# A change to a kernel

A Trainium2 kernel in raw Bass. Each change is traced through the code before it is run; then its result is given, and at the end why.

## The inputs

From the reference program:

~~~python
D_MODEL = 1024
BATCH = 1
SEQ = 256
DEPTH = 1
ATT_HEADS = 8
HEAD_DIM = 64
ATT_WIDTH = ATT_HEADS * HEAD_DIM
CONV_GROUPS = 8
CONV_WIDTH = D_MODEL - ATT_WIDTH
CONV_K = 3
FFN_CONV_K = 3
D_FF = 2816
Q_BLOCK = 128
RMS_EPS = 1e-6
IN_COLS = 3 * ATT_WIDTH + 3 * CONV_WIDTH + 2 * D_MODEL
IN_SPLITS = (ATT_WIDTH, 2 * ATT_WIDTH, 3 * ATT_WIDTH,
             3 * ATT_WIDTH + CONV_WIDTH, 3 * ATT_WIDTH + 2 * CONV_WIDTH,
             3 * ATT_WIDTH + 3 * CONV_WIDTH, 3 * ATT_WIDTH + 3 * CONV_WIDTH + D_MODEL)
GDN_HEADS = 8
GDN_DK = 128
GDN_DV = 128
GDN_CONV = 4
GDN_CHUNK = 64
FOX_HEADS = 8
FOX_DH = 128
FOX_BLOCK = 128
D_FF_2 = 4 * D_MODEL
EPS = 1e-6
GDN_QK_W = GDN_HEADS * GDN_DK
GDN_V_W = GDN_HEADS * GDN_DV
FOX_W = FOX_HEADS * FOX_DH
IN_SPLITS_2 = (GDN_QK_W, GDN_QK_W, GDN_V_W, GDN_V_W, GDN_HEADS, GDN_HEADS,
             FOX_W, FOX_W, FOX_W, FOX_HEADS, D_MODEL, D_MODEL)
N_IN = sum(IN_SPLITS_2)
_drawn_inputs = setup_inputs
def setup_inputs(seed=0):
    out = dict(first_inputs(seed))
    for name, value in second_inputs(seed + 1).items():
        if name != "x":
            out[name + "_2"] = value
    return out
def setup_inputs(seed=0):
    import zlib
    import numpy as np
    out = dict(_drawn_inputs(seed))
    spreads = {}
    factors = {'norm_mix_g_2': 7.848,
     'gdn_norm_g_2': 8.0,
     'fox_q_norm_g_2': 21.394,
     'fox_k_norm_g_2': 8.0,
     'norm_mlp_g_2': 16.811}
    for name, (base, spread) in spreads.items():
        noise = np.random.default_rng([zlib.crc32(name.encode()), seed]).standard_normal(out[name].shape)
        drawn = base * np.exp(spread * noise) if base else spread * noise
        out[name] = __import__('jax').numpy.asarray(drawn.astype(out[name].dtype))
    for name, factor in factors.items():
        out[name] = (out[name] * factor).astype(out[name].dtype)
    return out
~~~

## The kernel

This version passes the check below. Parts that the changes do not touch are left out, as marked.

~~~python
from contextlib import ExitStack
import concourse.bass as bass
from concourse import mybir
F32 = mybir.dt.float32
F32R = mybir.dt.float32r
ALU = mybir.AluOpType
ACT = mybir.ActivationFunctionType
AX = mybir.AxisListType.X
P = 128
T = 256
D = 1024
DC = D // P
# ... lines 13 to 19 left out
NRAW = 3
NW = 3
AHEAD = 2
MAIN = 3
# ... lines 24 to 30 stand in the diff
class Steps:
    def __init__(self, sem, *names):
        self.sem, self.names = sem, names
    def __call__(self, name, n=0):
        return self.sem, n * len(self.names) + self.names.index(name) + 1
class Side:
    def __init__(self):
        self.now = []
    def add(self, work):
        self.now.append(work)
    def tick(self):
# ... lines 42 to 47 stand in the diff
    def to(self, n):
        assert n >= self.now
        for _ in range(n - self.now):
            yield
        self.now = n
# ... lines 53 to 63 left out
def pause(n):
    for _ in range(n):
        yield
def two_blocks(nc, x, norm_mix_pre, w_in, conv_mix_w, w_att_branch, w_conv_branch, w_out, norm_mix_post,
# ... lines 68 to 71 left out
    with ctx:
        base = 16640
        off = {"p": 0}
        def at(name, shape, o, dt=F32):
# ... lines 76 to 83 left out
        def sem(name):
            return ctx.enter_context(nc.semaphore(name))
        def steps(name, *names):
            return Steps(sem(name), *names)
        RAW = [fixed(f"raw{i}", [P, 2048]) for i in range(NRAW)]
        WH = [fixed(f"wh{i}", [P, 2048], F32R) for i in range(NW)]
        WL = [fixed(f"wl{i}", [P, 2048], F32R) for i in range(NW)]
# ... lines 91 to 96 left out
        XH = fixed("xh", [P, 8, T], F32R)
        XL = fixed("xl", [P, 8, T], F32R)
# ... lines 99 to 101 left out
        GP = fixed("gp", [P, D])
# ... lines 103 to 116 left out
        CG = {"mix": 0, "ffn": 8, "mix2": 16, "mlp2": 24, "cmix": 32, "gn": 44, "fq": 45, "fk": 46,
              "cfa": 47, "cfg": 113, "gdn": 179}
        R0 = -(-(base + off["p"]) // 512) * 512 - base
        assert base + R0 + 80 * KB + STAYS <= nc.sbuf_usable_end, (base + R0 + 80 * KB, nc.sbuf_usable_end)
        def reg(name, shape, kb, dt=F32, place=0):
            return at(name, shape, R0 + kb * KB + place, dt)
# ... lines 123 to 133 left out
        ycH = reg("ycH", [P, 4, T], 37, F32R, place=MOVES)
        ycL = reg("ycL", [P, 4, T], 41, F32R, place=MOVES)
        oH = reg("oH", [P, 4, T], 45, F32R, place=MOVES)
        oL = reg("oL", [P, 4, T], 49, F32R, place=MOVES)
        sga = reg("sga", [P, 8, T], 53, place=MOVES)
        sgc = [reg(f"sgc{i}", [P, 2, T], 61 + 2 * i, place=MOVES) for i in range(2)]
        mcv = reg("mcv", [P, 8, T], 65, place=MOVES)
        mt = [reg(f"mt{i}", [P, 2, T], 73 + 2 * i, place=MOVES) for i in range(2)]
        m1H = reg("m1H", [P, 8, T], 0, F32R, place=STAYS)
        m1L = reg("m1L", [P, 8, T], 8, F32R, place=STAYS)
        fH = reg("fH", [P, FC1, T], 0, F32R, place=STAYS)
        fL = reg("fL", [P, FC1, T], 22, F32R, place=STAYS)
# ... lines 146 to 152 stand in the diff
        gv = reg("gv", [P, 8, T], 16)
        fqm = reg("fqm", [P, 2, D], 24)
        fkm = reg("fkm", [P, 2, D], 32)
        fvm = reg("fvm", [P, 2, D], 40)
        fqT = XS[:].rearrange("p a (c t) -> p (a c) t", t=T)
        fkT = fqm[:].rearrange("p a (h d) -> p h a d", h=8)
        jk = [reg(f"jk{i}", [P, 512], 2 * i) for i in range(2)]
        sS = [reg(f"sS{i}", [P, 384], 48 + 1.5 * i) for i in range(2)]
        sT = [reg(f"sT{i}", [P, 384], 51 + 1.5 * i) for i in range(2)]
        CL = reg("CL", [64, T], 54)
        CX = reg("CX", [64, T], 55)
        CR = [reg(f"CR{i}", [64, T], 56 + i) for i in range(2)]
        stt2 = reg("stt2", [P, 8, 8], 58)
        HM = reg("HM", [64, 8], 58.5)
        gst = reg("gst", [24, T], 59)
        obH = reg("obH", [P, 8, T], 60, F32R, place=MOVES)
        obL = reg("obL", [P, 8, T], 68, F32R, place=MOVES)
        E0 = FG[:].rearrange("p a (h t) -> p (a h) t", t=T)
        E1 = GP[:].rearrange("p (h t) -> p h t", h=8)
        (G_g, G_beta, G_G, G_G2, G_cross, G_os, G_lf, G_sq, G_sk, G_D, G_Dd, G_rt) = (gv_[:, i, :, :] for i in range(12))
# ... lines 173 to 186 left out
        oaH = reg("oaH", [P, 8, T], 24, F32R, place=MOVES)
        oaL = reg("oaL", [P, 8, T], 32, F32R, place=MOVES)
        mH = reg("mH", [P, 8, T], 0, F32R, place=STAYS)
        mL = reg("mL", [P, 8, T], 8, F32R, place=STAYS)
        sgb = [reg(f"sgb{i}", [P, 2, T], 76 + 2 * i, place=MOVES) for i in range(2)]
        f2H = reg("f2H", [P, FC2, T], 0, F32R, place=STAYS)
        f2L = reg("f2L", [P, FC2, T], 32, F32R, place=STAYS)
        rr = [reg(f"rr{i}", [P, 2, T], 64 + 2 * i, place=STAYS) for i in range(3)]
        PS = [ctx.enter_context(nc.psum_tensor(f"ps{i}", [P, 512], F32)) for i in range(8)]
# ... lines 196 to 203 left out
        def mid(ap, n):
            return ap.unsqueeze(1).broadcast_to([ap.shape[0], n, ap.shape[1]])
        def last(ap, n):
            return ap.unsqueeze(2).broadcast_to([ap.shape[0], ap.shape[1], n])
        def e_of(r):
            hs = slice(4 * (r % 2), 4 * (r % 2) + 4)
            return E1[:, hs, :] if r >= 2 else E0[:, hs, 0:P]
# ... lines 211 to 216 left out
        ld_x = [sem(f"ld_x{a}") for a in range(2)]
        ld_r, ld_rows, ld_hb, ld_gp, ld_gn, ld_gsw, stored = (
# ... lines 219 to 224 stand in the diff
        mm = steps("mm_end", "part")
        cst = steps("constants", "id0", "id", "np", "on", "tri0", "tri", "uf0", "uf", "ui0", "ui1", "ui", *(f"uv{k}" for k in range(6)),
# ... lines 227 to 235 left out
        x2h = steps("x2_hi", "hi")
        x2l = steps("x2_lo", "lo")
# ... lines 238 to 242 left out
        gn = steps("gains_turned", "g0", "rest")
# ... lines 244 to 266 left out
        sdv = steps("small_dve", "gst", "gsm", "x1", "mx1", "sp1", "na", "g", "mx2", "sp2", "x2", "mx3", "sp3", "lf", "c1", "c2",
                    "GG")
# ... lines 269 to 271 left out
        edv = steps("e_dve", "d")
        eac = steps("e_act", "x")
        ecr = steps("e_cross", "c")
# ... lines 275 to 281 left out
        fnk = steps("fqk_done", "fin")
# ... lines 283 to 285 left out
        fox_dve = [steps(f"fox_dve{i}", "add", "r0", "r1", "rec", "ol") for i in range(2)]
# ... lines 287 to 327 left out
        fin = steps("final_x", "x")
# ... lines 329 to 336 left out
        units = []
        frees = []
        def unit_of(src, r0, kc, c0, mode, free=None, k0=0, first=True):
# ... lines 340 to 397 left out
        for i in range(2):
            for n in range(8):
                unit_of(w_down_2[0], 4 * P * n, 4, 512 * i, "A", [fin("x", 2 * i + a) for a in range(2)] if n == 7 else None,
                        k0=4 * n, first=n == 0)
        NU = len(units)
        (U_QK, U_V, U_CV, U_GC, U_GA, U_YA, U_WO, U_UP, U_DN, U_FQ, U_FV, U_GK, U_GB, U_GZ, U_G2, U_YG, U_WO2, U_UP2,
         U_DN2) = (0, 4, 6, 12, 20, 24, 28, 32, 54, 66, 74, 78, 90, 98, 102, 106, 110, 114, 130)
        assert NU == 146 and NRAW == NW
        def halves_of(u):
            kc = units[u][1]
            return (0, (kc + 1) // 2), ((kc + 1) // 2, kc)
        lo_at = {}
        n_lo = [0, 0]
        for u in range(NU):
            for h in range(2):
# ... lines 413 to 421 stand in the diff
        ends_at = {}
        for us in ([u] for u in range(NU)):
# ... lines 424 to 428 left out
        def ended(u, part=1):
            return mm("part", ends_at[u, part])
        def main_ps(u, a=0):
            return PS[(units[u][3] + a) % MAIN][:]
        def sync(e):
            xv = x[0].rearrange("(a p) n -> p a n", p=P)
            chunks = "a (c p) -> (a c) p"
            def weights(u):
                src, s = units[u][0], u % NRAW
                if u >= NRAW:
                    e.wait_ge(*lo_at[u - NRAW, 0])
                    e.wait_ge(*lo_at[u - NRAW, 1])
# ... lines 441 to 447 stand in the diff
                             (R1[24:32, :], norm_mlp_g_2.rearrange(chunks, p=P)),
                             (R1[32:44, :], conv_mix_w[0].rearrange(chunks, p=P)),
# ... lines 450 to 462 left out
            for u in range(NRAW, U_UP + 3):
# ... lines 464 to 466 left out
            e.dma_start(GN[:], norm_mix_g_2[0].partition_broadcast(P)).then_inc(ld_gn, 16)
# ... lines 468 to 472 left out
            for i in range(2):
                for a in range(2):
                    e.wait_ge(*fin("x", 2 * i + a))
                    e.dma_start(ov[:, a, 512 * i:512 * i + 512], XRES[:, a, 512 * i:512 * i + 512]).then_inc(stored, 16)
            e.wait_ge(stored, 64)
        def gpsimd(e):
# ... lines 479 to 533 left out
            def rstd(pows, a, total, summed):
                e.wait_ge(*summed)
                in_turn()
                signals(e.tensor_scalar(rs[:, a:a + 1], total, 1.0 / D, 1e-6, ALU.mult, ALU.add), pows)
                in_turn()
                signals(e.tensor_tensor(rs[:, 2 + a:3 + a], rs[:, a:a + 1], npow[:, 0:1], ALU.pow), pows)
            def low(u):
                k, kc = halves_of(u)[1]
                H, L, R = (tile_of(t, u)[:, k:kc, :] for t in (WH, WL, RAW))
                e.wait_ge(*hi("half", 2 * u + 1))
                in_turn()
                signals(e.tensor_tensor(L, R, H.bitcast(F32), ALU.subtract), lop)
# ... lines 546 to 548 left out
            def unit(u, at=None, begins=None):
                if u + AHEAD in POOL_HALF:
                    soon.add(later(lambda: low(u + AHEAD), 4))
                for t in range(1, ticks(u) + 1):
                    if t == at:
                        begins()
                    soon.tick()
                    side.tick()
            def part():
                for _ in range(4):
                    soon.tick()
                    side.tick()
# ... lines 561 to 577 left out
            def up_product(i):
                yield from pause(4)
                s = i % 2
# ... lines 581 to 588 stand in the diff
                signals(e.memset(CL[0:8, :], 1.0), spl)
                in_turn()
                signals(e.memset(CX[:], 0.0), spl)
                in_turn()
                signals(e.memset(CX[32:64, :], 1.0), spl)
                in_turn()
                signals(e.memset(HM[:], 0.0), spl)
                for k in range(2):
                    v = HM[32 * k:32 * k + 32, :]
# ... lines 598 to 611 stand in the diff
                sums, root = ((G_sq, G_sk)[k][:, a, hs], (G_D, G_Dd)[k][:, a, hs])
                yield from pause(2)
                e.wait_ge(*fnr("red", n))
                in_turn()
                signals(e.tensor_scalar(sums, sums, 1.0 / 128, 1e-6, ALU.mult, ALU.add), fnp[k])
                in_turn()
                signals(e.tensor_tensor(root, sums, npow[:, 0:4], ALU.pow), fnp[k])
                if k == 0:
                    in_turn()
                    signals(e.tensor_scalar(root, root, 128 ** -0.5, None, ALU.mult), fnp[k])
            def fox_bias(s, i):
                h = s + 2 * i
# ... lines 624 to 633 stand in the diff
                        fox_bias(s, i + 1)
                    yield from pause(22)
            def gdn():
                at = Ticks()
                yield from at.to(8)
# ... lines 639 to 644 left out
                yield from at.to(squares_at(3) + 4)
# ... lines 646 to 649 left out
                yield from at.to(solve_at(1) + 5)
                side.add(o_norm(0))
                yield from at.to(solve_at(1) + 11)
# ... lines 653 to 657 left out
                signals(e.tensor_tensor(G_fac[:, a, :], G_os[:, a, :], npow[:, 0:8], ALU.pow), onP)
# ... lines 659 to 664 stand in the diff
            for s in range(2):
# ... lines 666 to 673 left out
            for i in range(FC1):
                unit(U_UP + i)
                if i % 2:
# ... lines 677 to 694 stand in the diff
                unit(U_FQ + n + 1, 5, lambda n=n: side.add(fox_norm(n)))
# ... lines 696 to 701 stand in the diff
            for u in range(U_GK + 9, U_UP2):
# ... lines 703 to 711 left out
        def vector(e):
            soon, side = Side(), Side()
            def low(u, h):
                k, kc = halves_of(u)[h]
                H, L, R = (tile_of(t, u)[:, k:kc, :] for t in (WH, WL, RAW))
                e.wait_ge(*hi("half", 2 * u + h))
                e.tensor_tensor(L, R, H.bitcast(F32), ALU.subtract).then_inc(lo.sem)
            def lows(u):
                yield
                low(u, 0)
                if u in POOL_HALF or u in LATE_LO:
                    return
                yield from pause(3)
                low(u, 1)
            def unit(u, at=None, begins=None):
                if u == 0:
                    soon.add(later(lambda: (low(1, 0), low(1, 1)), 1))
                if u + AHEAD < NU:
                    soon.add(lows(u + AHEAD))
                for t in range(1, ticks(u) + 1):
                    if t == at:
                        begins()
                    soon.tick()
                    side.tick()
            def part(u=None):
                if u is not None:
                    soon.add(lows(u))
                for _ in range(4):
                    soon.tick()
                    side.tick()
# ... lines 742 to 745 left out
            def end_of(u, part=1):
                e.wait_ge(*ended(u, part))
# ... lines 748 to 752 left out
            def x_low(n, gcol, c):
                b = 3 + c // 2
                e.wait_ge(*xth("hi", 8 * turn_of(n) + (c | 1)))
                e.scalar_tensor_tensor(XL[:, c, :], PS[b][:, (c % 2) * 256:(c % 2 + 1) * 256], COLS[:, gcol + c:gcol + c + 1],
                                       XH[:, c, :].bitcast(F32), ALU.mult, ALU.subtract).then_inc(xtl.sem)
# ... lines 758 to 778 left out
            def x2_low(a, h):
                e.wait_ge(*x2h("hi", 2 * a + h))
                e.tensor_tensor(x2_part(XL, a, h), x2_ps(a, h), x2_part(XH, a, h).bitcast(F32), ALU.subtract).then_inc(x2l.sem)
            def rest_of_cols():
                yield from pause(17)
                e.wait_ge(*gn("rest"))
# ... lines 785 to 839 left out
            def small():
# ... lines 841 to 843 left out
                copy(gst[:], ps[0:24, 0:256]).then_inc(sdv.sem)
                yield from pause(3)
                e.wait_ge(*spe("turn"))
                copy(gsm[:], ps[:, 256:304].rearrange("p (a n) -> p a n", a=2)).then_inc(sdv.sem)
                yield
                tmp, tmp2, tmp3 = (stt2[:, k:k + 2, :] for k in (0, 2, 4))
                e.wait_ge(*sdv("gsm"))
                e.wait_ge(ld_hb, 48)
                e.tensor_tensor(G_g, gsm[:, :, 0:8], mid(hb[:, 0, :], 2), ALU.add).then_inc(sdv.sem)
                e.wait_ge(*sac("ln1"))
                e.tensor_scalar(G_G, G_g, 1.0, 0.0, ALU.mult, ALU.max).then_inc(sdv.sem)
                e.wait_ge(*sdv("mx1"))
                e.tensor_tensor(G_G, G_G, tmp, ALU.add).then_inc(sdv.sem)
                e.wait_ge(*sac("ea"))
                e.tensor_scalar(hb[:, 1, :], hb[:, 1, :], -1.0, None, ALU.mult).then_inc(sdv.sem)
                e.wait_ge(*sdv("na"))
                e.tensor_tensor(G_g, G_G, mid(hb[:, 1, :], 2), ALU.mult).then_inc(sdv.sem)
                e.wait_ge(*sac("ln2"))
                e.tensor_scalar(tmp3, gsm[:, :, 8:16], -1.0, 0.0, ALU.mult, ALU.max).then_inc(sdv.sem)
                e.wait_ge(*sdv("mx2"))
                e.tensor_tensor(tmp3, tmp3, tmp2, ALU.add).then_inc(sdv.sem)
                e.tensor_tensor(gsm[:, :, 16:24], gsm[:, :, 16:24], mid(hb[:, 2, :], 2), ALU.add).then_inc(sdv.sem)
                e.wait_ge(*sac("ln3"))
                e.tensor_scalar(G_gl, gsm[:, :, 16:24], -1.0, 0.0, ALU.mult, ALU.max).then_inc(sdv.sem)
                e.wait_ge(*sdv("mx3"))
                e.tensor_tensor(G_gl, G_gl, tmp2, ALU.add).then_inc(sdv.sem)
                e.wait_ge(*sdv("sp3"))
                e.tensor_scalar(G_lf, G_gl, -1.0, None, ALU.mult).then_inc(sdv.sem)
# ... lines 872 to 874 left out
                copy(CL[32:40, :], PS[4][32:40, 0:256]).then_inc(sdv.sem)
                e.wait_ge(*spl("cx"))
                e.tensor_scalar(CX[0:8, :], PS[4][0:8, 0:256], -1.0, None, ALU.mult).then_inc(sdv.sem)
# ... lines 878 to 896 stand in the diff
                sums, root = ((G_sq, G_sk)[k][:, a, hs], (G_D, G_Dd)[k][:, a, hs])
                v = (fqm, fkm)[k][:, a, 512 * (i // 2):512 * (i // 2) + 512]
                yield from pause(2)
                e.wait_ge(*fnsq("sq", n))
                e.tensor_reduce(sums, heads4(jk[n % 2][:]), AX, ALU.add).then_inc(fnr.sem)
                yield from pause(5)
                e.wait_ge(*fnp[k](("c", "b")[k], i))
                e.tensor_tensor(heads4(v), heads4(v), last(root, P), ALU.mult).then_inc(fnd.sem)
            def fox_attention(s):
                S, O, sc = PS[3 + s], PS[5 + s], sS[s]
                halves = ((0, 128), (128, 384))
                m0, l0 = (stt2[:, k, 2 * s:2 * s + 2] for k in (6, 7))
# ... lines 909 to 934 left out
            def gdn():
                at = Ticks()
# ... lines 937 to 952 left out
                e.wait_ge(*gnd("D"))
                e.wait_ge(*ecr("c", 1))
# ... lines 955 to 1006 left out
            def solve(g):
# ... lines 1008 to 1012 left out
                if g:
                    yield from at.to(solve_at(g) + 5)
                    side.add(o_norm(0))
                    yield from at.to(solve_at(g) + 11)
# ... lines 1017 to 1028 left out
            def o_turn():
                tmps = Tm[:, 0].rearrange("p h d -> p (h d)")
                for i in range(4):
# ... lines 1032 to 1038 left out
                    e.scalar_tensor_tensor(tmp, PS[3 + i][:], COLS[:, CG["gn"]:CG["gn"] + 1], flat(gz[:, sl, :]), ALU.mult,
# ... lines 1040 to 1053 left out
            e.wait_ge(*gn("g0"))
            copy(COLS[:, 0:8], PS[7][:, 0:8]).then_inc(cols.sem)
            scaled(0, 0)
            scaled(0, 1)
# ... lines 1058 to 1064 stand in the diff
            for u in range(U_CV):
                unit(u)
# ... lines 1067 to 1110 left out
            low(U_UP + 1, 1)
# ... lines 1112 to 1122 left out
            unit(u, 5, lambda: post(1, u, 0, 0))
            post(1, u, 0, 1)
# ... lines 1125 to 1151 stand in the diff
                unit(U_FQ + n + 1, 5, lambda n=n: side.add(fox_norm(n)))
# ... lines 1153 to 1158 stand in the diff
                side.add(gdn())
                for c in range(4):
# ... lines 1161 to 1199 left out
            def last_factor(a):
                f = factor[:, a:a + 1]
                e.wait_ge(*nsq("sq", 6 + a))
                e.tensor_scalar(f, ss[:, a:a + 1], 1.0 / D, 1e-6, ALU.mult, ALU.add).then_inc(f3.sem)
# ... lines 1204 to 1219 left out
            def final(i, a):
# ... lines 1221 to 1223 left out
                mac(v, main_ps(U_DN2 + 8 * i + 7, a), factor[:, a:a + 1], v).then_inc(fin.sem)
# ... lines 1225 to 1229 left out
        def scalar(e):
            soon, side = Side(), Side()
            def high(u, h):
                k, kc = halves_of(u)[h]
# ... lines 1234 to 1241 stand in the diff
                high(u, 1)
            def unit(u, at=None, begins=None):
                if u == 0:
                    high(1, 0)
                    high(1, 1)
                if u + AHEAD < NU:
                    high(u + AHEAD, 0)
                    soon.add(second_high(u + AHEAD))
                for t in range(1, ticks(u) + 1):
                    if t == at:
                        begins()
                    soon.tick()
                    side.tick()
            def part(u=None):
                if u is not None:
                    high(u, 0)
                    soon.add(second_high(u))
                for _ in range(4):
                    soon.tick()
                    side.tick()
            def end_of(u, part=1):
                e.wait_ge(*ended(u, part))
            def copy(o, i, scale=1.0):
                return e.activation(o, i, ACT.Copy, scale=scale)
            def exp_ln_table():
                e.preload_act_table_set(EXP_LN)
# ... lines 1268 to 1272 left out
            def x_high(n, gcol, g):
                e.wait_ge(*ntr("turn", 4 * turn_of(n) + g))
                for c in (2 * g, 2 * g + 1):
                    e.activation(XH[:, c, :], PS[3 + g][:, (c % 2) * 256:(c % 2 + 1) * 256], ACT.Identity,
# ... lines 1277 to 1286 left out
            def x2_high(a, h):
                e.wait_ge(*x2t("t", 2 * a + h))
                copy(x2_part(XH, a, h), x2_ps(a, h)).then_inc(x2h.sem)
            def attention(s):
# ... lines 1291 to 1293 left out
                for i in range(4):
# ... lines 1295 to 1300 left out
                    e.activation(ex[:], ex[:], ACT.Exp, scale=-1.0).then_inc(me.sem)
# ... lines 1302 to 1305 left out
                    e.activation(d[:], d[:], ACT.Exp).then_inc(me.sem)
# ... lines 1307 to 1327 left out
            def small():
                yield from pause(5)
                tmp, tmp2, tmp3 = (stt2[:, k:k + 2, :] for k in (0, 2, 4))
                e.wait_ge(*sdv("x1"))
                e.activation(tmp, G_g, ACT.Abs).then_inc(sac.sem)
                e.wait_ge(*sac("ab1"))
                e.activation(tmp, tmp, ACT.Exp, scale=-1.0).then_inc(sac.sem)
                e.wait_ge(*sac("ex1"))
                e.activation(tmp, tmp, ACT.Ln, bias=1.0).then_inc(sac.sem)
                e.wait_ge(ld_hb, 48)
                e.activation(hb[:, 1, :], hb[:, 1, :], ACT.Exp).then_inc(sac.sem)
                e.activation(tmp2, gsm[:, :, 8:16], ACT.Abs).then_inc(sac.sem)
                e.wait_ge(*sac("ab2"))
                e.activation(tmp2, tmp2, ACT.Exp, scale=-1.0).then_inc(sac.sem)
                e.wait_ge(*sac("ex2"))
                e.activation(tmp2, tmp2, ACT.Ln, bias=1.0).then_inc(sac.sem)
                e.wait_ge(*sdv("sp2"))
                e.activation(G_beta, tmp3, ACT.Exp, scale=-1.0).then_inc(sac.sem)
                e.wait_ge(*sdv("x2"))
                e.activation(tmp2, gsm[:, :, 16:24], ACT.Abs).then_inc(sac.sem)
                e.wait_ge(*sac("ab3"))
# ... lines 1349 to 1359 stand in the diff
                        for j in range(4):
# ... lines 1361 to 1371 stand in the diff
                key = ("fq", "fk")[k]
                dst = (fqT[:, hs, a * P:(a + 1) * P], fkT[:, hs, a, :])[k]
                e.wait_ge(*fev("ev", n))
                if n >= 2:
                    e.wait_ge(*fnr("red", n - 2))
                e.activation(jk[n % 2][:], (fqm, fkm)[k][:, a, 512 * (i // 2):512 * (i // 2) + 512], ACT.Square
                             ).then_inc(fnsq.sem)
                yield from pause(14)
                e.wait_ge(*fnt("t", n))
                e.activation(dst, heads4(PS[6 + n % 2][:]), ACT.Identity, scale=COLS[:, CG[key]:CG[key] + 1]).then_inc(fnk.sem)
            def fox_attention(s):
                S, O, sc = PS[3 + s], PS[5 + s], sS[s]
                halves = ((0, 128), (128, 384))
                m0, l0 = (stt2[:, k, 2 * s:2 * s + 2] for k in (6, 7))
                me, dv = fox_act[s], fox_dve[s]
                yield from pause(15)
                for i in range(4):
# ... lines 1389 to 1391 left out
                    for n, (u, v) in enumerate(halves):
                        e.activation(sc[:, u:v], sc[:, u:v], ACT.Exp, bias=m0[:, n:n + 1], accum_out=l0[:, n:n + 1]
# ... lines 1394 to 1443 left out
            def chain(c):
                a, g = c // 2, c % 2
                Z = Tm[:, a, 4 * g:4 * g + 4, :]
                at = Ticks()
                for i in levels:
                    yield from at.to(level_at(c, i) + 1)
                    e.wait_ge(*ch_pe[c](f"t{i}"))
                    copy(Z, heads4(PS[3 + c][:])).then_inc(ch_act[c].sem)
            def solve(g):
                hsl = slice(4 * g, 4 * g + 4)
                pe, me = so_pe[g], so_act[g]
                at = Ticks()
                for k, step in enumerate(("W0", "o0", "W1", "o1")):
                    yield from at.to(solve_at(g) + (1, 5, 7, 10)[k])
# ... lines 1458 to 1485 left out
            exp_ln_table()
            for a in range(2):
# ... lines 1488 to 1497 stand in the diff
                unit(U_QK + i)
                end_of(U_QK + i)
# ... lines 1500 to 1525 left out
            for i in range(4):
# ... lines 1527 to 1530 left out
                if i < 3:
                    exp_ln_table()
# ... lines 1533 to 1564 left out
            def keep_fqk(n):
                a, sl = n % 2, slice(512 * (n % 4 // 2), 512 * (n % 4 // 2) + 512)
                keep_half(U_FQ + (n | 1), a, (fqm, fkm)[n // 4][:, a, sl], fev)
                side.add(fox_norm(n))
# ... lines 1569 to 1572 left out
            post(1, u, 0, 1)
# ... lines 1574 to 1605 stand in the diff
                unit(U_FQ + n + 1, 5, lambda n=n: keep_fqk(n))
# ... lines 1607 to 1612 stand in the diff
                unit(u, 5, lambda u=u, sl=sl: keep_half(u, 0, fvm[:, 0, sl], fvv))
# ... lines 1614 to 1676 left out
        def tensor(e):
# ... lines 1678 to 1682 left out
            def unit(u, xh, xl, x_hi=None, x_lo=None, fresh=False, by_parts=False, at=None, begins=None):
                _, kc, mode, bank, k0, first, done = units[u]
# ... lines 1685 to 1724 left out
            def part(u, a, xh, xl, x_hi, x_lo, at=None, begins=None):
                _, kc, _, bank, k0, first, done = units[u]
                half = kc // 2
                H, L = tile_of(WH, u), tile_of(WL, u)
                order = [(q, 0) for q in range(kc)] + [(q, 2) for q in range(half)]
                order += [(q, 1) for q in range(kc)] + [(q, 2) for q in range(half, kc)]
                for n, (q, j) in enumerate(order):
                    if first and n == 0:
                        e.wait_ge(*frees[bank + a - MAIN])
                    if a == 0 and q in (0, half):
                        if j == 0:
                            e.wait_ge(*hi("half", 2 * u + (q > 0)))
                        if j == 2:
                            e.wait_ge(*lo_at[u, int(q > 0)])
                    if j == 0:
                        e.wait_ge(*x_hi(a, k0 + q))
                    if j == 1:
                        e.wait_ge(*x_lo(a, k0 + q))
                    X, W = (xh, xl, xh)[j][:, k0 + q, a * P:(a + 1) * P], (H, H, L)[j][:, q, :]
                    ends = n == len(order) - 1
                    k = e.matmul(main_ps(u, a), X, W, start=first and n == 0, stop=done and ends, skip_group_check=True)
                    if ends:
                        k.then_inc(mm.sem)
                    if n % 3 == 2:
                        side.tick()
                        if n // 3 + 1 == at:
                            begins()
# ... lines 1752 to 1765 left out
            def x2_turn(a, h):
                e.wait_ge(*nsc(("lo", "up")[h], 4 + a))
                for c in range(4):
                    k = turn(x2_ps(a, h)[:, c, :], XS[:, a, (4 * h + c) * P:(4 * h + c + 1) * P])
                k.then_inc(x2t.sem)
            def x2_hi(a, q):
                return x2h("hi", 2 * a + q // 4)
            def x2_lo(a, q):
# ... lines 1774 to 1788 left out
            def rest_of_gains():
# ... lines 1790 to 1794 left out
                k.then_inc(gn.sem)
# ... lines 1796 to 1825 left out
            def small():
                ps, ps4, ps5 = PS[3], PS[4], PS[5]
                e.wait_ge(*gwh("hi"))
                e.wait_ge(*gwl("lo"))
                for q in range(8):
                    e.wait_ge(*x2_lo(1, q))
                    for j, (l, r) in enumerate(((gswH, XH), (gswL, XH), (gswH, XL))):
                        k = e.matmul(ps[0:24, 0:256], l[:, q, :], r[:, q, :], start=q == 0 and j == 0, stop=q == 7 and j == 2)
                k.then_inc(spe.sem)
                yield from pause(3)
                e.wait_ge(*sdv("gst"))
                for a in range(2):
                    k = e.transpose(ps[:, 256 + 24 * a:280 + 24 * a], gst[:, a * P:(a + 1) * P], ident[0:24, 0:24])
                k.then_inc(spe.sem)
                yield from pause(8)
                e.wait_ge(*sdv("lf"))
                e.wait_ge(*cst("uf"))
                for r in (0, 32):
                    mul(ps4[r:r + 8, 0:128], G_lf[:, 0, :], UF[:], True, True)
                    mul(ps4[r:r + 8, 128:256], G_lf[:, 0, :], ones[:], True, False)
                    k = mul(ps4[r:r + 8, 128:256], G_lf[:, 1, :], UF[:], False, True)
                k.then_inc(spe.sem)
                yield
                e.wait_ge(*sdv("g"))
                e.wait_ge(*cst("ob"))
                gg = G_g.rearrange("p a h -> p (a h)")
                mul(ps5[:, 0:16], UI[:], gg)
                mul(ps5[:, 16:32], UV[:], gg)
# ... lines 1854 to 1871 stand in the diff
                e.wait_ge(*fnd("s", n))
                if n >= 2:
                    e.wait_ge(*fnk("fin", n - 2))
                for j in range(4):
                    h = 4 * (i // 2) + j
                    t = turn(PS[6 + n % 2][:, j * P:(j + 1) * P], (fqm, fkm)[k][:, a, h * P:(h + 1) * P])
                t.then_inc(fnt.sem)
            def fox_attention(s):
# ... lines 1880 to 1882 left out
                for i in range(4):
                    h = s + 2 * i
                    e.wait_ge(*fnk("fin", 7))
                    e.wait_ge(*po("cr", i))
# ... lines 1887 to 1894 stand in the diff
                    mul(S[:, 128:384], CL[:, 128:256], CR[s][:], False, True).then_inc(me.sem)
# ... lines 1896 to 1908 left out
            def gdn():
                at = Ticks()
                for r in range(8):
                    yield from at.to(squares_at(r))
# ... lines 1913 to 1922 left out
                for h in range(NH):
                    yield from at.to(head_at(h))
# ... lines 1925 to 1933 left out
            def turned_v(c):
                a, g = c // 2, c % 2
                at = Ticks()
                yield from at.to(turn_v_at(c))
# ... lines 1938 to 1970 left out
            def solve(g):
# ... lines 1972 to 1992 left out
                yield from at.to(solve_at(g) + 9)
# ... lines 1994 to 2006 left out
            e.transpose(PS[7][:, 0:8], R1[0:8, :], ident[0:8, 0:8]).then_inc(gn.sem)
            norm(0)
            side.add(rest_of_gains())
            for i in range(4):
                unit(U_QK + i, XH, XL, **(x_of(0) if i == 0 else {}))
            for u in range(U_V, U_CV):
                unit(u, XH, XL)
            for s in range(2):
                side.add(attention(s))
            for u in range(U_CV, U_GC):
                unit(u, XH, XL)
            for i in range(4):
                unit(U_GC + 2 * i, XH, XL)
                unit(U_GC + 2 * i + 1, ycH, ycL, lambda q: cva("hi", q // 2), lambda q: cvd("lo", q // 2))
            for i in range(4):
                unit(U_GA + i, XH, XL)
# ... lines 2023 to 2028 left out
            for v in range(FC1):
                unit(U_UP + v, XH, XL, **(x_of(1) if v == 0 else {}))
            for u in range(U_DN, AHEAD2[0]):
                unit(u, fH, fL, lambda q: fhi("hi", q // 2), lambda q: flo("lo", q // 2))
            for a in range(2):
# ... lines 2034 to 2049 stand in the diff
                unit(U_FQ + n + 1, XH, XL, at=5, begins=lambda n=n: side.add(fox_norm(n)))
# ... lines 2051 to 2056 stand in the diff
                    side.add(turned_v(c))
                for c in range(4):
# ... lines 2059 to 2061 left out
            for u in range(U_FV, U_GB):
                unit(u, XH, XL, at=6 if u == U_GK + 8 else None, begins=gdn_begins)
            for i in range(4):
                unit(U_GB + 2 * i, XH, XL)
                unit(U_GB + 2 * i + 1, obH, obL, lambda q: fox_act[q % 2]("oh", q // 2), lambda q: fox_dve[q % 2]("ol", q // 2))
            for u in range(U_GZ, U_YG):
                unit(u, XH, XL, at=4 if u == U_G2 else None, begins=lambda: side.add(o_turn()))
# ... lines 2069 to 2074 left out
            for i in range(FC2 // 2):
                unit(U_UP2 + i, XH, XL, **(x_of(3) if i == 0 else {}))
# ... lines 2077 to 2088 left out
def kernel(**inputs):
# ... lines 2090 to 2094 left out
    for name in _INS:
        a = _np.ascontiguousarray(inputs[name])
        arrays[f"in_{name}"] = a
        args.append(nc.dram_tensor(f"in_{name}", a.shape, mybir.dt.from_np(a.dtype), kind="ExternalInput").ap())
    args.append(nc.dram_tensor("out_0", (1, T, D), F32, kind="ExternalOutput").ap())
# ... lines 2100 to 2102 left out
~~~

## The check

Each version is built for the chip and then run in the instruction-level simulator with its race detector on. The run must end, and the outputs must be finite and agree with the reference within bounds. A version can fail by a data race, a semaphore race, a deadlock, NaN or inf, wrong values, a read of memory that it has not written, or a refusal by the build. The simulator fills memory that was never written with NaN and refuses most reads of bytes that still belong to an earlier tile. The race detector takes semaphore waits and drains, with what follows from them, as order. Queue order serves between TensorE's matmuls and transposes, except in the row-tile case below; on another engine it does not order a compute instruction's write after an earlier compute instruction's read, whatever the distance. It also counts as data races, when nothing orders them, two engines on one PSUM bank and 32-partition quadrant, reads included; two matmuls from different row tiles of one tiling mode into one bank and quadrant; and two Pool instructions in which different Q7 cores both read or both write the same 16 partitions, the cores being counted from each operand's start partition. A wait on an engine's compute instruction covers its earlier compute instructions. Most reads of SBUF or PSUM bytes last written under another tensor's name are refused, padding included.

## Change 1, to the kernel above

~~~diff
--- before.py
+++ after.py
@@ -24,7 +24,7 @@
 STAYS, MOVES = 256, 192
 COLUMNS = {"A": 512, "B": 256}
 WARM = (12, 4, 12)
-POOL_HALF = frozenset([*range(26, 33), 66, 68, *range(74, 87)])
+POOL_HALF = frozenset([0, *range(26, 33), *range(78, 87)])
 LATE_LO = frozenset([33])
 LEVELS = (16, 32, 64)
 EXP_LN = "natural_log_exp_and_others"
@@ -42,6 +42,8 @@
         for work in list(self.now):
             if next(work, self) is self:
                 self.now.remove(work)
+def decays_at(r):
+    return 16 + 10 * r
 class Ticks:
     def __init__(self):
         self.now = 0
@@ -146,7 +148,9 @@
         ya = [reg(f"ya{i}", [P, 2, T], 44 + 2 * i, place=STAYS) for i in range(2)]
         yg = [reg(f"yg{i}", [P, 2, T], 48 + 2 * i, place=STAYS) for i in range(2)]
         gsw = reg("gsw", [P, 8, 24], 76)
-        GN = reg("gn", [P, D], 60)
+        GN = reg("gn", [P, D], 52)
+        WH.append(reg("wh3", [P, 2048], 60, F32R, place=STAYS))
+        WL.append(reg("wl3", [P, 2048], 68, F32R, place=STAYS))
         gswH = reg("gswH", [P, 8, 24], 76.75, F32R)
         gswL = reg("gswL", [P, 8, 24], 77.5, F32R)
         gkq = reg("gkq", [P, 8, 2, T], 0)
@@ -219,6 +223,7 @@
             sem(n) for n in ("ld_r", "ld_rows", "ld_hb", "ld_gp", "ld_gn", "ld_gsw", "stored"))
         N_ROWS = 14
         raw = [sem(f"raw_in{i}") for i in range(NRAW)]
+        raw_rest = sem("raw_in_rest")
         hi = steps("w_hi", "half")
         lo = steps("w_lo", "half")
         lop = steps("w_lo_pool", "half")
@@ -413,9 +418,14 @@
                 by = int(h == 1 and u in POOL_HALF)
                 lo_at[u, h] = (lo, lop)[by]("half", n_lo[by])
                 n_lo[by] += 1
+        FIRST_X2 = range(U_FQ + 1, U_FQ + 4)
+        def buffer_of(t, u):
+            if t is RAW:
+                return RAW[u % NRAW]
+            return t[NW] if u == U_FQ else t[(u - int(u > U_FQ)) % NW]
         def tile_of(t, u):
             _, kc, mode = units[u][:3]
-            return t[u % NRAW][:, 0:kc * COLUMNS[mode]].rearrange("p (k n) -> p k n", n=COLUMNS[mode])
+            return buffer_of(t, u)[:, 0:kc * COLUMNS[mode]].rearrange("p (k n) -> p k n", n=COLUMNS[mode])
         def ticks(u):
             return units[u][1] * COLUMNS[units[u][2]] // 256
         AHEAD2, BEHIND2 = range(U_FQ - 3, U_FQ), range(U_FQ, U_FQ + 3)
@@ -441,7 +451,9 @@
                 e.dma_start(tile_of(RAW, u), src).then_inc(raw[s], 16)
             for a in range(2):
                 e.dma_start(XRES[:, a, :], xv[:, a, :]).then_inc(ld_x[a], 16)
-            for u in range(NRAW):
+            for k, signal in ((0, raw[0]), (4, raw_rest)):
+                e.dma_start(tile_of(RAW, 0)[:, k:k + 4, :], units[0][0][:, k:k + 4, :]).then_inc(signal, 16)
+            for u in range(1, NRAW):
                 weights(u)
             for dst, src in ((R1[8:16, :], norm_ffn_pre.rearrange(chunks, p=P)),
                              (R1[16:24, :], norm_mix_g_2.rearrange(chunks, p=P)),
@@ -581,8 +593,7 @@
                 e.wait_ge(*fge("ge", i))
                 in_turn()
                 signals(e.tensor_tensor(ya[s][:], ya[s][:], yg[s][:], ALU.mult), fpr)
-            def small():
-                yield from pause(11)
+            def small_constants():
                 in_turn()
                 signals(e.memset(CL[:], 0.0), spl)
                 in_turn()
@@ -598,14 +609,14 @@
                     in_turn()
                     signals(e.affine_select(out=v, in_=v, compare_op=ALU.not_equal, fill=1.0, base=0, pattern=[[-1, 8]],
                               channel_multiplier=1), spl)
-                yield from pause(5)
+            def decays():
+                at = Ticks()
                 for r in range(4):
-                    yield
+                    yield from at.to(decays_at(r) + 5)
                     v = e_of(r)
                     e.wait_ge(*eac("x", r))
                     in_turn()
                     signals(e.tensor_tensor(v, v, mid(UF[:], 4), ALU.mult), epl)
-                    yield from pause(2)
             def fox_norm(n):
                 k, i, a = n // 4, n % 4, n % 2
                 hs = slice(4 * (i // 2), 4 * (i // 2) + 4)
@@ -624,10 +635,9 @@
                 in_turn()
                 signals(e.tensor_tensor(CR[s][:], CX[:], HM[:, h:h + 1].broadcast_to([64, T]), ALU.mult), fox_pool[s])
             def fox_attention(s):
-                yield from pause(13)
                 e.wait_ge(*sdv("c2"))
                 fox_bias(s, 0)
-                yield from pause(2)
+                yield from pause(15)
                 for i in range(4):
                     if i < 3:
                         e.wait_ge(*fox_pe[s]("s", i))
@@ -659,6 +669,7 @@
             constants()
             for a in range(2):
                 rstd(nrs, a, ss[:, a:a + 1], nsq("sq", a))
+            low(0)
             side.add(late_constants())
             for u in range(U_CV):
                 unit(u)
@@ -677,18 +688,17 @@
                     soon.add(up_product(i // 2))
             for u in range(U_DN, AHEAD2[0]):
                 unit(u)
+            small_constants()
             for a in range(2):
                 rstd(prs, a, ss[:, 2 + a:3 + a], pred("sum", 2 + a))
                 e.wait_ge(*px("x", 2 + a))
                 rstd(nrs, a, ss[:, a:a + 1], nsq("sq", 4 + a))
-                low(U_FQ + 2 * a)
             side.add(fox_norm(0))
             part()
             part()
             part()
             side.add(fox_norm(1))
             part()
-            side.add(small())
             for n in range(2, 8, 2):
                 if n > 2:
                     unit(U_FQ + n)
@@ -696,6 +706,7 @@
                 side.add(fox_norm(n + 1))
             for s in range(2):
                 side.add(fox_attention(s))
+            side.add(decays())
             for u in range(U_FV, U_GK + 8):
                 unit(u)
             unit(U_GK + 8, 6, lambda: side.add(gdn()))
@@ -878,19 +889,19 @@
                 yield from pause(3)
                 e.wait_ge(*spe("gs"))
                 copy(gv_[:, 2:5].rearrange("p n a h -> p (n a h)"), PS[5][:, 0:48]).then_inc(sdv.sem)
-                yield from pause(2)
+            def decays():
+                at = Ticks()
                 for r in range(4):
-                    yield
-                    a, h4, b = r // 2, r % 2, 3 + r % 2
+                    yield from at.to(decays_at(r) + 1)
+                    a, h4 = r // 2, r % 2
                     e.wait_ge(*epe("e", r))
                     e.wait_ge(*sdv("GG"))
                     for j in range(4):
                         h = 4 * h4 + j
                         for n, since in enumerate((G_G, G_G2)):
-                            k = e.tensor_scalar(e_of(r)[:, j, 64 * n:64 * n + 64], PS[b][:, j * P + 64 * n:j * P + 64 * n + 64],
+                            k = e.tensor_scalar(e_of(r)[:, j, 64 * n:64 * n + 64], PS[7][:, j * P + 64 * n:j * P + 64 * n + 64],
                                                 since[:, a, h:h + 1], 0.0, ALU.subtract, ALU.min)
                     k.then_inc(edv.sem)
-                    yield from pause(2)
             def fox_norm(n):
                 k, i, a = n // 4, n % 4, n % 2
                 hs = slice(4 * (i // 2), 4 * (i // 2) + 4)
@@ -1058,7 +1069,6 @@
             low(0, 0)
             for c in range(4):
                 x_low(0, CG["mix"], c)
-            low(0, 1)
             for c in range(4, 8):
                 x_low(0, CG["mix"], c)
             side.add(rest_of_cols())
@@ -1125,27 +1135,27 @@
             for v in range(U_DN + 6, AHEAD2[0]):
                 unit(v)
             part(U_FQ - 1)
-            part()
+            part(U_FQ)
             part()
             post(1, U_FQ - 1, 1, 0)
-            low(U_FQ, 0)
             x2_scaled(0)
             low(U_FQ + 1, 0)
             x2_low(0, 0)
+            x2_low(0, 1)
             post(1, U_FQ - 1, 1, 1)
-            x2_low(0, 1)
             low(U_FQ + 1, 1)
             low(U_FQ + 2, 0)
             x2_scaled(1)
+            low(U_FQ + 2, 1)
             x2_low(1, 0)
             x2_low(1, 1)
             side.add(fox_norm(0))
             part()
+            part(U_FQ + 3)
+            side.add(small())
+            part(U_FQ + 4)
+            side.add(fox_norm(1))
             part()
-            part(U_FQ + 3)
-            side.add(fox_norm(1))
-            part(U_FQ + 4)
-            side.add(small())
             for n in range(2, 8, 2):
                 if n > 2:
                     unit(U_FQ + n)
@@ -1153,6 +1163,7 @@
                 side.add(fox_norm(n + 1))
             for s in range(2):
                 side.add(fox_attention(s))
+            side.add(decays())
             for i in range(4):
                 unit(U_FV + i)
             def gdn_begins():
@@ -1234,8 +1245,10 @@
                 s = u % NRAW
                 if h == 0:
                     e.wait_ge(raw[s], 16 * (u // NRAW + 1))
-                    if u >= NW:
-                        e.wait_ge(*ended(u - NW))
+                    if u >= NW and u != U_FQ:
+                        e.wait_ge(*ended(u - NW - int(u in FIRST_X2)))
+                elif u == 0:
+                    e.wait_ge(raw_rest, 16)
                 e.activation(tile_of(WH, u)[:, k:kc, :], tile_of(RAW, u)[:, k:kc, :], ACT.Copy).then_inc(hi.sem)
             def second_high(u):
                 yield
@@ -1349,11 +1362,11 @@
                 e.activation(tmp2, tmp2, ACT.Exp, scale=-1.0).then_inc(sac.sem)
                 e.wait_ge(*sac("ex3"))
                 e.activation(tmp2, tmp2, ACT.Ln, bias=1.0).then_inc(sac.sem)
-                yield from pause(9)
+            def decays():
                 e.wait_ge(*sdv("GG"))
-                yield from pause(2)
+                at = Ticks()
                 for r in range(4):
-                    yield
+                    yield from at.to(decays_at(r) + 3)
                     v = e_of(r)
                     e.wait_ge(*edv("d", r))
                     if r >= 2:
@@ -1361,11 +1374,10 @@
                             h = 4 * (r % 2) + j
                             for n in range(2):
                                 k = e.activation(E0[:, h, P + 64 * n:P + 64 * n + 64],
-                                                 PS[3 + r % 2][:, j * P + 64 * n:j * P + 64 * n + 64], ACT.Exp,
+                                                 PS[7][:, j * P + 64 * n:j * P + 64 * n + 64], ACT.Exp,
                                                  bias=G_cross[:, n, h:h + 1])
                         k.then_inc(ecr.sem)
                     e.activation(v, v, ACT.Exp).then_inc(eac.sem)
-                    yield from pause(2)
             def fox_norm(n):
                 k, i, a = n // 4, n % 4, n % 2
                 hs = slice(4 * (i // 2), 4 * (i // 2) + 4)
@@ -1488,10 +1500,10 @@
                 e.wait_ge(ld_x[a], 16)
                 squares(a)
             high(0, 0)
+            high(0, 1)
             e.wait_ge(*cols("g0"))
             x_high(0, CG["mix"], 0)
             x_high(0, CG["mix"], 1)
-            high(0, 1)
             x_high(0, CG["mix"], 2)
             x_high(0, CG["mix"], 3)
             for i in range(4):
@@ -1574,32 +1586,32 @@
             for v in range(U_DN + 6, AHEAD2[0]):
                 unit(v)
             part(U_FQ - 1)
-            part()
+            part(U_FQ)
             part()
             post(1, U_FQ - 1, 1, 0)
             e.wait_ge(*px("x", 2))
             squares(0)
-            high(U_FQ, 0)
-            high(U_FQ, 1)
             high(U_FQ + 1, 0)
+            high(U_FQ + 1, 1)
             x2_high(0, 0)
+            high(U_FQ + 2, 0)
+            x2_high(0, 1)
             post(1, U_FQ - 1, 1, 1)
-            high(U_FQ + 1, 1)
-            x2_high(0, 1)
-            high(U_FQ + 2, 0)
+            high(U_FQ + 2, 1)
             e.wait_ge(*px("x", 3))
             squares(1)
-            high(U_FQ + 2, 1)
+            high(U_FQ + 3, 0)
             keep_fqk(0)
             x2_high(1, 0)
             x2_high(1, 1)
+            high(U_FQ + 3, 1)
+            exp_ln_table()
             part()
             part()
-            part(U_FQ + 3)
+            side.add(small())
+            part(U_FQ + 4)
             keep_fqk(1)
-            part(U_FQ + 4)
-            exp_ln_table()
-            side.add(small())
+            part()
             for n in range(2, 8, 2):
                 if n > 2:
                     unit(U_FQ + n)
@@ -1607,6 +1619,7 @@
                 keep_fqk(n + 1)
             for s in range(2):
                 side.add(fox_attention(s))
+            side.add(decays())
             for i in range(2):
                 u, sl = U_FV + 2 * i + 1, slice(512 * i, 512 * i + 512)
                 unit(u - 1)
@@ -1854,18 +1867,21 @@
                 mul(ps5[:, 32:40], UL[:], G_g[:, 0, :])
                 mul(ps5[:, 40:48], UL[:], G_g[:, 0, :], True, False)
                 mul(ps5[:, 40:48], ONE0[:], G_g[:, 1, :], False, True).then_inc(spe.sem)
-                yield from pause(4)
+            def decays():
+                at = Ticks()
                 for r in range(4):
-                    a, h4, b = r // 2, r % 2, 3 + r % 2
-                    if r >= 2:
-                        e.wait_ge(*edv("d", r - 2))
+                    yield from at.to(decays_at(r))
+                    a, h4 = r // 2, r % 2
+                    if r:
+                        e.wait_ge(*edv("d", r - 1))
                     else:
-                        e.wait_ge(*sdv("c2"))
+                        e.wait_ge(*fnk("fin", 7))
+                    if r > 2:
+                        e.wait_ge(*ecr("c", r - 3))
                     for j in range(4):
-                        k = e.matmul(PS[b][:, j * P:(j + 1) * P], G_g[:, a, 4 * h4 + j:4 * h4 + j + 1].broadcast_to([P, P]),
+                        k = e.matmul(PS[7][:, j * P:(j + 1) * P], G_g[:, a, 4 * h4 + j:4 * h4 + j + 1].broadcast_to([P, P]),
                                      UI[:], start=True, stop=True)
                     k.then_inc(epe.sem)
-                    yield from pause(3)
             def fox_norm(n):
                 k, i, a = n // 4, n % 4, n % 2
                 yield from pause(13)
@@ -1887,8 +1903,7 @@
                     if i:
                         e.wait_ge(*ac("sT", i - 1))
                     else:
-                        e.wait_ge(*edv("d", 3))
-                        e.wait_ge(*ecr("c", 1))
+                        e.wait_ge(*sdv("GG"))
                     mul(S[:, 0:128], fqT[:, h, 0:128], fkT[:, h, 0, :], True, False)
                     mul(S[:, 0:128], CL[:, 0:128], CR[s][:, 0:128], False, True)
                     mul(S[:, 128:384].rearrange("p (a d) -> p a d", a=2), fqT[:, h, 128:256], fkT[:, h], True, False)
@@ -2034,16 +2049,17 @@
                 for u in AHEAD2:
                     part(u, a, fH, fL, lambda a, q: fhi("hi", q // 2), lambda a, q: flo("lo", q // 2),
                          at=3 if (u, a) == (U_FQ - 1, 1) else None, begins=lambda: x2_turn(0, 0))
-            part(U_FQ, 0, XH, XL, x2_hi, x2_lo, at=2, begins=lambda: x2_turn(0, 1))
+            x2_turn(0, 1)
+            part(U_FQ, 0, XH, XL, x2_hi, x2_lo)
             part(U_FQ + 1, 0, XH, XL, x2_hi, x2_lo)
             side.add(fox_norm(0))
-            part(U_FQ + 2, 0, XH, XL, x2_hi, x2_lo)
-            x2_turn(1, 0)
-            part(U_FQ, 1, XH, XL, x2_hi, x2_lo, at=2, begins=lambda: x2_turn(1, 1))
+            part(U_FQ + 2, 0, XH, XL, x2_hi, x2_lo, at=3, begins=lambda: x2_turn(1, 0))
+            x2_turn(1, 1)
+            part(U_FQ, 1, XH, XL, x2_hi, x2_lo)
+            side.add(small())
             part(U_FQ + 1, 1, XH, XL, x2_hi, x2_lo)
             side.add(fox_norm(1))
             part(U_FQ + 2, 1, XH, XL, x2_hi, x2_lo)
-            side.add(small())
             for n in range(2, 8, 2):
                 if n > 2:
                     unit(U_FQ + n, XH, XL)
@@ -2051,6 +2067,7 @@
                 side.add(fox_norm(n + 1))
             for s in range(2):
                 side.add(fox_attention(s))
+            side.add(decays())
             def gdn_begins():
                 side.add(gdn())
                 for c in range(4):
~~~

### Trace

1. The hunks, in order:
- `POOL_HALF` gains 0 and loses 66, 68 and 74 to 77: who subtracts each low half, hence the `lo`/`lop` counts.
- `decays_at(r)` = 16, 26, 36, 46.
- `GN` moves from 60 to 52 KB; `wh3` and `wl3` are added at 60 and 68 KB with `place=STAYS`.
- `raw_in_rest` semaphore; `buffer_of` sends U_FQ (66) to slot 3 and shifts later units by one.
- Sync loads unit 0 in two halves.
- Pool: `small_constants`, `decays`, `fox_bias` pauses, `low(0)`, removed `low(U_FQ + 2 * a)`.
- Vector and Scalar: `decays` split from `small`, bank 3/4 to `PS[7]`, reordered lows and highs, `part` arguments, `high` waits.
- Tensor: `decays` on `PS[7]`, attention's first wait becomes `sdv("GG")`, turns and `small` moved.

2. Low counts. `lo_at` counts in unit order, skipping `POOL_HALF` second halves. Pool runs `low(0)` first, then `low(u + AHEAD)` for 26 onward, then 78 to 86 (called from unit 76 onward), ascending. Vector issues 66/0, 66/1 through `part(U_FQ)` over its ticks and the following `part()`, then 67/0, 67/1, 68/0, 68/1. Units 66 and 68 left `POOL_HALF`, and `low(U_FQ + 2, 1)` was added to match. The orders agree.

3. Does unit 0's split lose a wait? `raw[0]` gets 16 from half 0 and `raw_rest` 16 from half 1. `high(0, 0)` waits 16; `high(0, 1)` takes `elif u == 0` and waits `raw_rest`. Unit 3's load raises `raw[0]` to 32 = 16·(3//3+1). Pool's `low(0)` waits `hi("half", 1)`, so it inherits the rest; unit 3's load waits `lo_at[0, 1]`. Closed.

4. Slot rotation of weights: 65 → 65%3 = 2; 66 → slot 3; 67 → 66%3 = 0; 68 → 1; 69 → 2; 70 → 0. The waits: 67 waits `ended(63)` (slot 0), 68 waits 64 (slot 1), 69 waits 65 (slot 2), 70 is outside `FIRST_X2` and waits 67 (slot 0). Each is the previous owner. Unit 66 waits on no unit, so slot 3 depends on whatever used its bytes before.

5. Scalar's `hi` order: `part(U_FQ)` gives 66/0 and 66/1, then 67, 68, 69, 70 in pairs. Index 2u+h stays sequential.

6. PSUM in `decays`: Tensor r = 0 waits `fnk("fin", 7)`, so the last reader of `PS[7]` in fox_norm is done. r = 1 waits `edv("d", 0)`, r = 2 waits `edv("d", 1)`, r = 3 waits `edv("d", 2)` and `ecr("c", 0)`, Scalar's read of bank 7 for r = 2. Scalar reads r = 2 after `edv("d", 2)`, so Vector and Scalar do not read bank 7 together. Attention uses `PS[3+s]` and `PS[5+s]`, banks 3 to 6. Its removed waits guarded banks 3 and 4 against decays, which no longer use them; `sdv("GG")`, last in `sdv`, covers the evacuations there.

7. Addresses of the moved buffers. `reg` places at `R0 + kb * KB + place`, with `STAYS` = 256. KB is not printed, but `f2H` (32·256·4 bytes = 32 KB) followed by `f2L` at 32 fits 1024. Then:
- `yg0`: 48·1024+256 = 49408 to 51456.
- `yg1`: 50·1024+256 = 51456 to 53504.
- `GN`, no place: 52·1024 = 53248, 1024 floats, to 57344.
- `wh3`: 61440+256 = 61696 to 69888.
- `wl3`: 69632+256 = 69888 to 78080.
- `gsw`, no place: 77824 to 78592.
So `GN`'s first 256 bytes (columns 0 to 63) are `yg1`'s last 256 bytes (second row of the `[P, 2, T]` tile, t = 192 to 255). `wl3` also covers `gsw`'s first 256 bytes (77824 to 78080). At the old place, 61440, `GN` was clear of `yg1`.

8. Are the overlapping bytes alive together? `yg1` serves every odd `up_product(i)`: `s = i % 2`, and `e.tensor_tensor(ya[s][:], ya[s][:], yg[s][:], ALU.mult)` reads the whole tile, so the gate step that raises `fge` fills the whole tile. FC1 = 22 units, products 0 to 10, so odd i = 1, 3, 5, 7, 9. Product 1 needs units U_UP+2 and U_UP+3; product 9 needs up to U_UP+19.

9. When is `GN` loaded? Sync runs `for u in range(NRAW, U_UP + 3)`, then `e.dma_start(GN[:], norm_mix_g_2[0].partition_broadcast(P)).then_inc(ld_gn, 16)`. The loop stops at weight U_UP+2; the weights from U_UP+3 come from later lines of the same queue, left out. Could a hidden wait before the GN load hold it until product 9 is over? Not from Sync's order: product 9 needs weight U_UP+19, which the visible loop does not reach, so such a wait would block its own feed unless the unseen body loads further units. Hence the GN write is issued before product 1's operands can exist, and `yg1` is still to be written five times.

10. Does anything order the GN DMA against those writes? Its completion is `ld_gn`, whose waiter is naturally the consumer of GN, `x2_scaled`, after the FFN. The gate's writer waits on matmul ends. The weight for U_UP+3 follows on the same queue, but the Trainium skill's DMA page says that two DMAs through the same engine are not ordered and that only the completion semaphore gives order. So no printed line waits for `ld_gn` between the DMA's write of 53248 to 53503 and the engine's write of `yg1` for product 1. The wait lines around the gate are left out, but nothing there had reason to wait for `ld_gn`.

11. What follows if that access were somehow ordered? The gate steps of the odd products 1 to 9 would overwrite GN columns 0 to 63, and `x2_scaled` would read bytes last written under `yg1`'s name, a refusal. That comes later in the run than the write of `yg1` for product 1.

12. The `wl3` overlap: `low(66, 1)` writes elements up to the tile's end (kc = 4, 512 columns, the full 2048), over `gsw[:, 0:2]` and part of row 2. The load and split of `gsw` are in left-out lines, so its order is undetermined; this is a second overlap of the same sort.

13. Other moved reads. `small_constants` writes `CL`, `CX`, `HM` (54 to 59 KB) after the FFN units on Pool, now before the prs waits. `GN` at 52 to 56 KB lies on `CL` (55296 to 56320) and `CX` (56320 to 57344). `small_constants()` precedes `rstd(prs, ...)` on Pool, while `x2_scaled` still has to read GN columns 512 to 1023 afterwards. Its only visible predecessors are `unit` ticks and lows. So the memsets of `CL[:]` and `CX[:]` also land on GN (partitions 0 to 63) before Vector's GN reads.

14. Weighing: slots, counts and bank 7 close; the GN placement does not. Nearest in time is the GN DMA against `yg1`, with no printed wait for `ld_gn`; then Pool's memsets of `CL` and `CX` against GN's reads, then `wl3` on `gsw`. The race detector should report the first. A refusal of bytes under another name is the alternative should an unseen wait order the load. The forecast is a data race.

Verdict before the run: it fails with a data race (chance of passing: 4 in 100).

### Result

The version read memory that it had not written, or went out of bounds.

~~~text
RuntimeError: Attempt to read data for sbuf tensor gn_121 (id: 78) accessed memory that's potentially conflicting with
  - yg1_119 (line 78, 
~~~

## Trying a fix

Steps 7 and 11 found it: `gn_121` is `GN`, starting at 53248, and `yg1_119` is `yg1`, ending at 53504. The numbers 78 name the tensor's id and a source line; the message is cut there. Steps 12 and 13 name the same slip at `gsw`, `CL` and `CX`.

~~~diff
--- before.py
+++ after.py
@@ -149,7 +149,7 @@
         yg = [reg(f"yg{i}", [P, 2, T], 48 + 2 * i, place=STAYS) for i in range(2)]
         gsw = reg("gsw", [P, 8, 24], 76)
-        GN = reg("gn", [P, D], 52)
-        WH.append(reg("wh3", [P, 2048], 60, F32R, place=STAYS))
-        WL.append(reg("wl3", [P, 2048], 68, F32R, place=STAYS))
+        GN = reg("gn", [P, D], 52, place=STAYS)
+        WH.append(reg("wh3", [P, 2048], 60, F32R))
+        WL.append(reg("wl3", [P, 2048], 68, F32R))
         gswH = reg("gswH", [P, 8, 24], 76.75, F32R)
         gswL = reg("gswL", [P, 8, 24], 77.5, F32R)
@@ -689,9 +689,10 @@
             for u in range(U_DN, AHEAD2[0]):
                 unit(u)
-            small_constants()
             for a in range(2):
                 rstd(prs, a, ss[:, 2 + a:3 + a], pred("sum", 2 + a))
                 e.wait_ge(*px("x", 2 + a))
                 rstd(nrs, a, ss[:, a:a + 1], nsq("sq", 4 + a))
+            e.wait_ge(*nsc("up", 5))
+            small_constants()
             side.add(fox_norm(0))
             part()
~~~

`GN` now begins at 53504, where `yg1` ends. `wl3` ends at 77824, where `gsw` begins, and `wh3` begins where `gst` ends. The memsets of `CL` and `CX` follow `nsc("up", 5)`, likely the last read of `GN`; the Pool results that Vector needs first still come first. The `spl` order is unchanged. Left-out tiles or waits near 60 KB, and the moved steps of `small`, remain the risk. Chance of passing: 77 in 100.

The patched version passed the check.

The run confirms that the patched version passes; it was not run on a chip. The new start of `GN` cures the refused read. That `nsc("up", 5)` marks the last read of `GN` is a guess at left-out lines. Pool gives up running its memsets before the second norm's scaling. Neither that wait nor the shift of `wh3` and `wl3` was tested alone, so neither is proven needed.

## Why change 1 failed

The rule comes from the check: most reads of bytes last written under another tensor's name are refused. Before the change `GN` began at 61440, past the end of every `ya` and `yg` tile, so the odd products could not touch it between its load and its use.

A chip would be harmed too (not run): gate values would replace 64 columns of the norm gain.

The trace in hindsight. Step 14 went wrong: "The race detector should report the first." and "The forecast is a data race." Step 11 had described this very refusal, but it was ranked behind a race.

The race rested on step 10: "nothing there had reason to wait for `ld_gn`", which leaves out that Scalar's `high` waits for the weight of U_UP+3, loaded after `GN` on the same queue. The refusal needed that order too, with the gate steps of five odd products, which fill `yg1` after the load is issued, and a reader of `GN` after the FFN. The step ranked the faults by nearness in time; whether anything orders the load before the gate steps' writes should have decided.

Step 13's overlap of `CL` and `CX` with `GN` is right in bytes, though its reader is unprinted; the patched version keeps the overlap and orders the memsets by a wait. It is not the slip of 256 bytes, as the text before the patch had it: it comes from the move to 52 KB with either offset. The patched `GN` ends at 57600 and so also covers the first 256 bytes of `CR[0]`, at 57344, which Pool's `fox_bias` writes only after that wait. Step 12's overlap of `wl3` with `gsw` is gone from the patched version, but no run shows that it would have tripped the check.

To carry over. When a buffer moves next to tiles placed with an extra offset, add up both ends in bytes. If a later tenant surely writes the overlap between the load and its read, forecast the refused read where waits order that write after the load, and a race where nothing does.
